# A change to a kernel

A Trainium2 kernel in Tile for eight cores. Each change is traced through the code before it is run; then its result is given, and at the end why.

## The inputs

From the reference program:

~~~python
D_MODEL = 1024
BATCH = 1
SEQ = 512
DEPTH = 1
HEAD_DIM = 64
MIX_WIDTH = D_MODEL
N_GROUPS = 4
GROUP_WIDTH = MIX_WIDTH // N_GROUPS
HEADS_PER_GROUP = GROUP_WIDTH // HEAD_DIM
FOX_HEADS = HEADS_PER_GROUP
MOBA_HEADS = HEADS_PER_GROUP
SB_HEADS = HEADS_PER_GROUP
SWA_HEADS = HEADS_PER_GROUP
SWA_KV_HEADS = SWA_HEADS // 2
SWA_KV_WIDTH = SWA_KV_HEADS * HEAD_DIM
QUERY_BLOCK = 128
MOBA_BLOCK = 256
MOBA_TOPK = 3
MOBA_QUERY_CHUNK = 32
SWA_WINDOW = 128
NUM_BUCKETS = 32
REL_MAX_DISTANCE = 1024
RMS_EPS = 1e-6
FORGET_BIAS_INIT = 2.0
NEG_INF = -1e30
ATTN_SCALE = HEAD_DIM ** -0.5
SPLIT_SIZES = (
    GROUP_WIDTH, GROUP_WIDTH, GROUP_WIDTH, FOX_HEADS, GROUP_WIDTH,
    GROUP_WIDTH, GROUP_WIDTH, GROUP_WIDTH, GROUP_WIDTH,
    GROUP_WIDTH, GROUP_WIDTH, GROUP_WIDTH, GROUP_WIDTH,
    GROUP_WIDTH, SWA_KV_WIDTH, SWA_KV_WIDTH, GROUP_WIDTH,
)
IN_WIDTH = sum(SPLIT_SIZES)
kernel_name = 'hybrid_fox_moba_stickbreak_swa_block'
_drawn_inputs = setup_float32
def setup_float32(seed: int = 0) -> dict:
    key = jax.random.key(0)
    ks = jax.random.split(key, 10)
    x = jax.random.normal(ks[0], (BATCH, SEQ, D_MODEL), jnp.float32)
    norm_gain = 1.0 + 0.02 * jax.random.normal(ks[1], (DEPTH, D_MODEL), jnp.float32)
    w_in = jax.random.normal(ks[2], (DEPTH, D_MODEL, IN_WIDTH), jnp.float32) * D_MODEL ** -0.5
    b_forget = FORGET_BIAS_INIT + 0.1 * jax.random.normal(ks[3], (DEPTH, FOX_HEADS), jnp.float32)
    fox_qk_gain = 1.0 + 0.02 * jax.random.normal(ks[4], (DEPTH, 2, HEAD_DIM), jnp.float32)
    moba_qk_gain = 1.0 + 0.02 * jax.random.normal(ks[5], (DEPTH, 2, HEAD_DIM), jnp.float32)
    swa_qk_gain = 1.0 + 0.02 * jax.random.normal(ks[6], (DEPTH, 2, HEAD_DIM), jnp.float32)
    sinks = 0.5 * jax.random.normal(ks[7], (DEPTH, SWA_HEADS), jnp.float32)
    w_out = jax.random.normal(ks[8], (DEPTH, MIX_WIDTH, D_MODEL), jnp.float32) * MIX_WIDTH ** -0.5
    rel_bias = 0.1 * jax.random.normal(ks[9], (NUM_BUCKETS, MOBA_HEADS + SWA_HEADS), jnp.float32)
    return {'x': x, 'norm_gain': norm_gain, 'w_in': w_in, 'b_forget': b_forget,
            'fox_qk_gain': fox_qk_gain, 'moba_qk_gain': moba_qk_gain, 'swa_qk_gain': swa_qk_gain,
            'sinks': sinks, 'w_out': w_out, 'rel_bias': rel_bias}
def setup_float32(seed=0):
    import zlib
    import numpy as np
    out = dict(_drawn_inputs(seed))
    spreads = {}
    factors = {'norm_gain': 6.858,
     'b_forget': 6.71,
     'fox_qk_gain': 8.0,
     'moba_qk_gain': 8.0,
     'swa_qk_gain': 8.0,
     'sinks': 8.0,
     'rel_bias': 8.0}
    for name, (base, spread) in spreads.items():
        noise = np.random.default_rng([zlib.crc32(name.encode()), seed]).standard_normal(out[name].shape)
        drawn = base * np.exp(spread * noise) if base else spread * noise
        out[name] = __import__('jax').numpy.asarray(drawn.astype(out[name].dtype))
    for name, factor in factors.items():
        out[name] = (out[name] * factor).astype(out[name].dtype)
    return out
def setup_inputs():
    return {k: jnp.asarray(v).astype(jnp.bfloat16) for k, v in setup_float32(0).items()}
~~~

## The kernel

This version passes the check below. Lines that stand in the diff are not repeated here, as marked.

~~~python
import math
import numpy as np
import ml_dtypes
from concourse import mybir, bass
from concourse.libnrt import PhysicalAddress, get_dma_mask_from_physical, logical_to_physical_core_id
from concourse.kernels.custom_comms.operand import DstId, remote_transfer
BF = mybir.dt.bfloat16
F16 = mybir.dt.float16
F32 = mybir.dt.float32
AF = mybir.ActivationFunctionType
OP = mybir.AluOpType
AX = mybir.AxisListType
NEG = -1e30
EPS = 1e-6
def input_shard_spec():
    return {}
def rel_bucket(dist):
    d = np.maximum(dist, 0)
    ratio = np.log(np.maximum(d, 1).astype(np.float32) / np.float32(16)) / np.float32(math.log(64.0))
    large = np.minimum(16 + (ratio * np.float32(16)).astype(np.int32), 31)
    return np.where(d < 16, d, large)
def masks(me, dests, per):
    taken, out = 0, {}
    for pd in sorted(dests, key=lambda d: bin(get_dma_mask_from_physical(me, d)).count("1")):
        free = get_dma_mask_from_physical(me, pd) & ~taken
        mine = [e for e in range(16) if free >> e & 1][:per]
        assert len(mine) == per
        out[pd] = sum(1 << e for e in mine)
        taken |= out[pd]
    return out
def consts():
    p = np.arange(128)[:, None]
    f = np.arange(128)[None, :]
    ident = (p == f).astype(np.float32)
    anti = (p + f == 127).astype(np.float32)
    causal = np.where(f > p, NEG, 0.0)
# ... lines 37 to 50 stand in the diff
    PE, ACT, DVE, POOL, SP = nc.tensor, nc.scalar, nc.vector, nc.gpsimd, nc.sync
    x, W, wout, out = ins["x"], ins["w_in"], ins["w_out"], outs[0]
    GROUPS = [list(range(8))]
    cb_np, oh_np = consts()
    cb_d = nc.inline_tensor(cb_np, name="cb_const")
    oh_d = nc.inline_tensor(oh_np, name="oh_const")
    nc_all = [mybir.EngineType.PE, mybir.EngineType.Activation, mybir.EngineType.DVE, mybir.EngineType.Pool, mybir.EngineType.SP]
# ... lines 58 to 67 stand in the diff
        ow = [T([128, 256], BF, f"o{w}") for w in range(2)]
        def arms():
            for arm in tc.SwitchCoreId([mybir.EngineType.Pool], n=128):
                rank = arm.logical % 8
                ph = [logical_to_physical_core_id(arm.logical - rank + r, arm.node_id_4, trn_type="TRN2") for r in range(8)]
                yield arm.pa.phys, rank, ph
        def send(pd, m, sem, src, dst):
            pa = PhysicalAddress.from_phys(pd)
            return remote_transfer(dst_ids=[DstId(rid=pa.rid, pnc=pa.pnc)], dma_engine_mask=m, remote_sem=sem, src=src, dst=dst)
        with tc.manual_schedule(), tc.collective(replica_groups=GROUPS, shared_outs=[t[:] for t in ya + oa], sems=4) as cc:
            cb = T([128, 5, 128], BF, "cb")
            cbv = cb_d[:, :].rearrange("p (a b) -> p a b", a=5)
            xt = T([128, 4, 1024], BF, "xt")
            for t in range(4):
# ... lines 82 to 97 stand in the diff
            onesb = T([128, 128], BF, "onesb")
            for z in (meanm, meanq, meank):
                DVE.memset(z[:], 0.0)
            DVE.memset(meanm[0:64, 0:64], 1.0 / 64)
            DVE.memset(meanm[64:128, 64:128], 1.0 / 64)
# ... lines 103 to 128 stand in the diff
            kvfix = ty * (h - (h >> 1)) * 64
            seg = {
                ("q", 0): o1 + ty * 2052, ("q", 1): o1 + ty * (3076 - 1028) + 1028,
                ("k", 0): o1 + ty * 2052 + 256, ("k", 1): o1 + ty * (3332 - 1284) + 1284 - kvfix,
                ("v", 0): o1 + ty * 2052 + 512, ("v", 1): o1 + ty * (3460 - 1540) + 1540 - kvfix,
                ("g", 0): o1 + ty * (2820 - 772) + 772, ("g", 1): o1 + ty * (3588 - 1796) + 1796,
            }
            bf_ = T([128, 1], BF, "bfcol")
            sk_ = T([128, 1], BF, "skcol")
            for n in "qkvg":
                for j in range(2):
                    off = nc.s_assert_within(seg[(n, j)], 0, 3844 - 64, skip_runtime_bounds_check_because="column offset of a head")
                    SP.dma_start(out=wr[n][:, :, 64 * j:64 * j + 64], in_=Wv[:, :, bass.ds(off, 64)])
                if n == "v":
                    SP.dma_start(out=wr["v"][:, :, 128:129], in_=Wv[:, :, bass.ds(h + 768, 1)])
# ... lines 144 to 161 stand in the diff
            id16 = T([128, 128], F16, "id16")
            DVE.tensor_copy(id16[:], ident)
            for t in range(4):
                tp = PS(f"tp{t}", BF)
# ... lines 166 to 181 stand in the diff
            ACT.activation(lns[:], ss[:], AF.Ln, scale=1.0 / 1024, bias=epsc[:])
# ... lines 183 to 189 stand in the diff
            def wfold(n):
                cols = 129 if n == "v" else 128
                w16[n] = T([128, 8, cols], F16, "w16" + n)
                for j in range(2):
                    sl = slice(64 * j, 64 * j + 64)
                    DVE.tensor_tensor(w16[n][:, :, sl], wr[n][:, :, sl], gb[:], op=OP.mult)
                if n == "v":
                    DVE.tensor_tensor(w16[n][:, :, 128:129], wr[n][:, :, 128:129], gn[:].unsqueeze(2), op=OP.mult)
# ... lines 198 to 241 stand in the diff
            up32 = T([128, 128], F32, "up32")
            POOL.tensor_copy(up32[:], upper)
            uf = T([128, 4], F32, "uf")
# ... lines 245 to 262 stand in the diff
                def s0(self):
# ... lines 264 to 277 stand in the diff
                    self.pt = PS("pt" + self.tag)
# ... lines 279 to 294 stand in the diff
                    PE.matmul(po[:, sl], lhsT=a, rhs=b, start=n == 0, stop=n == len(ops) - 1)
            def ymul(po, i):
# ... lines 297 to 366 stand in the diff
                    DVE.scalar_tensor_tensor(r3, neg, -1.0, cpad[:, :, 0:1], op0=OP.mult, op1=OP.subtract)
                    DVE.tensor_copy(cpad[:, :, 1:2], r3)
                    DVE.tensor_tensor(cpad[:, :, 2:3], r3, cpad[:, :, 1:2], op=OP.subtract)
                def crows():
                    cr = PS("cr", BF)
# ... lines 372 to 388 stand in the diff
                    PE.matmul(sc[:, S - 128:S], lhsT=ident, rhs=causal, start=False, stop=False)
                    PE.matmul(sc[:, 0:S], lhsT=qf[:, S - 128:S], rhs=kz[0][:, 0:S], start=False, stop=True)
                def mk_unit(j, i):
                    S = 128 * i + 128
# ... lines 393 to 431 stand in the diff
                    return bass.AP(tensor=a.tensor, offset=a.offset + n - 1, ap=[ap[0], [-1, n]])
# ... lines 433 to 509 stand in the diff
                                  start=c == 0, stop=c == 7)
                DVE.tensor_tensor(ow[w][:], op_[:, 0:256], xr[w][:], op=OP.add)
                for me, rank, ph in arms():
                    m = get_dma_mask_from_physical(me, ph[0])
                    m = sum(1 << e for e in [e for e in range(16) if m >> e & 1][:8])
                    cc.remote_dma_fused([send(ph[0], m, cc.sems[2 + w].sem, ow[w][:], oa[w][:, rank, :])])
                    if rank == 0:
                        cc.wait_inc(cc.sems[2 + w], 64, acquire=[oa[w][:]])
        with tc.If(pall == 0):
            for w in (1, 0):
                ov = out[0, 256 * w:256 * w + 256, :].rearrange("(r t) (q j) -> q t r j", r=8, q=4)
                for q in range(4):
                    (SP if q % 2 else ACT).dma_start(out=ov[q], in_=oa[w][32 * q:32 * q + 32])
~~~

## The check

Each version is built for the chip and then run in the instruction-level simulator with its race detector on. The run must end, and the outputs must be finite and agree with the reference within bounds. A version can fail by a data race, a semaphore race, a deadlock, NaN or inf, wrong values, a read of memory that it has not written, or a refusal by the build. The simulator fills memory that was never written with NaN and refuses most reads of bytes that still belong to an earlier tile. Tile gives a tile its slot at its first write; tiles of one tag take their slots in the order in which the code first writes them, while other ready work may be reordered; a deadlock over slots is found when the kernel is built.

## Change 1, to the kernel above

~~~diff
--- before.py
+++ after.py
@@ -37,14 +37,12 @@
     strict = np.where(f >= p, NEG, 0.0)
     upper = (p <= f).astype(np.float32)
     cb = np.concatenate([ident, anti, causal, strict, upper], 1).astype(ml_dtypes.bfloat16)
-    oh = np.zeros((64, 1024), np.float32)
+    oh = np.zeros((64, 2, 640), np.float32)
     for w in range(640):
         d = 511 - w
-        oh[rel_bucket(np.array(d)) if d >= 0 else 32, w] = 1.0 if d >= 0 else NEG
-    for w in range(384):
-        d = 255 - w
+        oh[rel_bucket(np.array(d)) if d >= 0 else 32, 0, w] = 1.0 if d >= 0 else NEG
         ok = 0 <= d < 128
-        oh[rel_bucket(np.array(d)) if ok else 32, 640 + w] = 1.0 if ok else NEG
+        oh[rel_bucket(np.array(d)) if ok else 32, 1, w] = 1.0 if ok else NEG
     return cb, oh.astype(ml_dtypes.bfloat16)
 def kernel(tc, ins, outs):
     nc = tc.nc
@@ -58,10 +56,16 @@
     with tc.sbuf_pool(name="sb", bufs=1) as sb, tc.psum_pool(name="ps", bufs=1) as pp:
         def T(shape, dt, name):
             return sb.tile(shape, dt, name=name)
-        def PS(name, dt=F32, shape=None):
-            return pp.tile(shape or [128, 512 if dt == F32 else 1024], dt, name=name, tag="ps", bufs=7)
-        def PO(name):
-            return pp.tile([128, 512], F32, name=name, tag="po", bufs=1)
+        banks = [pp.tile([128, 512], F32, name=f"bank{i}") for i in range(8)]
+        rot = {"list": [3, 4, 5, 6], "n": 0}
+        def PS(name, dt=F32, bank=None):
+            if bank is None:
+                bank = rot["list"][rot["n"] % len(rot["list"])]
+                rot["n"] += 1
+            ap = banks[bank][:]
+            return ap if dt == F32 else ap.bitcast(dt)
+        def rotate(*order):
+            rot["list"], rot["n"] = list(order), 0
         yw = [T([128, 256], BF, f"y{w}") for w in range(2)]
         ya = [T([128, 8, 32], BF, f"ya{w}") for w in range(2)]
         oa = [T([128, 8, 256], BF, f"oa{w}") for w in range(2)]
@@ -82,16 +86,24 @@
                 (SP if t % 2 == 0 else ACT).dma_start(out=xt[:, t, :], in_=x[0, 128 * t:128 * t + 128, :])
                 if t == 0:
                     ACT.dma_start(out=cb[:, 0, :], in_=cbv[:, 0, :])
-            pall = nc.partition_id()
             gn = T([128, 8], BF, "gn")
-            oh = T([64, 1024], BF, "oh")
+            oh = T([64, 640], BF, "oh")
             relx = T([64, 128], BF, "relx")
             gt = T([128, 128], BF, "gt")
             warm = T([128, 512], BF, "warm")
             DVE.memset(warm[:], 0.0)
+            wp = PS("wp")
+            for _ in range(6):
+                PE.matmul(wp[:], lhsT=warm[:, 0:128], rhs=warm[:], start=True, stop=True)
+            POOL.dma_start(out=gn[:], in_=ins["norm_gain"][0].rearrange("(p k) -> p k", p=128))
             DVE.memset(relx[:], 0.0)
             DVE.memset(relx[32:64, :], 1.0)
             DVE.memset(gt[:], 1.0)
+            ACT.preload_act_table_set("natural_log_exp_and_others")
+            pall = nc.partition_id()
+            ty = pall >> 2
+            h = pall & 3
+            ty1 = nc.s_assert_within(ty, 0, 1, skip_runtime_bounds_check_because="core index is below 8")
             meanm = T([128, 128], BF, "meanm")
             meanq = T([128, 128], BF, "meanq")
             meank = T([128, 128], BF, "meank")
@@ -103,26 +115,28 @@
             DVE.memset(meanq[64:128, 0:64], 1.0 / 64)
             DVE.memset(meank[64:128, 64:128], 1.0 / 64)
             DVE.memset(onesb[:], 1.0)
+            ones16 = T([128, 128], F16, "ones16")
+            DVE.memset(ones16[:], 1.0)
             ones32 = T([128, 128], F32, "ones32")
             DVE.memset(ones32[:], 1.0)
             epsc = T([128, 1], F32, "epsc")
             DVE.memset(epsc[:], EPS)
-            POOL.dma_start(out=gn[:], in_=ins["norm_gain"][0].rearrange("(p k) -> p k", p=128))
             POOL.dma_start(out=relx[0:32, 0:1], in_=ins["rel_bias"][:, bass.ds(pall, 1)])
-            POOL.dma_start(out=oh[:], in_=oh_d[:, :])
+            POOL.dma_start(out=oh[:], in_=oh_d[:, :, :].rearrange("k a b -> k (a b)")[:, bass.ds(ty1 * 640, 640)])
             POOL.dma_start(out=gt[0:2, 0:64], in_=ins["fox_qk_gain"][0])
             POOL.dma_start(out=gt[0:2, 64:128], in_=ins["moba_qk_gain"][0])
             POOL.dma_start(out=gt[2:4, 64:128], in_=ins["swa_qk_gain"][0])
             vz = [T([128, 4, 128], F16, f"vz{j}") for j in range(2)]
             kz = [T([128, 512], F16, f"kz{j}") for j in range(2)]
             cpad = T([128, 4, 128], BF, "cpad")
+            qs = T([128, 512], F16, "qs")
+            qw = T([128, 512], F16, "qw")
             gb = T([128, 8, 64], BF, "gb")
             POOL.tensor_copy(gb[:], gn[:].unsqueeze(2).to_broadcast([128, 8, 64]))
             for z in (*vz, *kz, cpad):
                 POOL.memset(z[:], 0.0)
-            ACT.preload_act_table_set("natural_log_exp_and_others")
-            ty = pall >> 2
-            h = pall & 3
+            POOL.memset(qs[64:128, :], 0.0)
+            POOL.memset(qw[0:64, :], 0.0)
             Wv = W[0].rearrange("(p k) e -> p k e", p=128)
             wr = {n: T([128, 8, 129 if n == "v" else 128], BF, "wr" + n) for n in "qkvg"}
             o1 = h * 64
@@ -144,18 +158,11 @@
                     SP.dma_start(out=bf_[:], in_=ins["b_forget"][0:1, bass.ds(h, 1)].to_broadcast([128, 1]))
                     SP.dma_start(out=sk_[:], in_=ins["sinks"][0:1, bass.ds(h, 1)].to_broadcast([128, 1]))
             SP.dma_start(out=cb[:, 1:5, :], in_=cbv[:, 1:5, :])
+            ext = T([1, 640], BF, "ext")
+            BT = T([128, 512], BF, "BT")
             wo = T([128, 8, 1024], BF, "wo")
-            for a in range(4):
-                SP.dma_start(out=wo[64 * (a % 2):64 * (a % 2) + 64, 4 * (a // 2):4 * (a // 2) + 4, :],
-                             in_=wout[0, 256 * a:256 * a + 256, :].rearrange("(c p) e -> p c e", p=64))
             xr = [T([128, 256], BF, f"xr{w}") for w in range(2)]
-            for w in range(2):
-                for q in range(4):
-                    SP.dma_start(out=xr[w][32 * q:32 * q + 32, :], in_=x[0, bass.ds(pall * 32 + 256 * w, 32), 256 * q:256 * q + 256])
             ident, anti, causal, strict, upper = (cb[:, a, :] for a in range(5))
-            wp = PS("wp")
-            for _ in range(8):
-                PE.matmul(wp[:], lhsT=warm[:, 0:128], rhs=warm[:], start=True, stop=True)
             xT = T([128, 8, 512], BF, "xT")
             ss = T([128, 4], F32, "ss")
             junk = T([128, 1024], BF, "junk")
@@ -166,16 +173,7 @@
                 xv = xt[:, t, :].rearrange("p (d k) -> p k d", k=8)
                 for k in range(8):
                     PE.transpose(tp[:, 128 * k:128 * k + 128], xv[:, k, :], ident)
-                tv = tp[:].rearrange("p (k t) -> p k t", k=8)
-                sl = slice(128 * t, 128 * t + 128)
-                if t < 3:
-                    DVE.tensor_copy(xT[:, :, sl], tv)
-                else:
-                    DVE.tensor_copy(xT[:, 0:5, sl], tv[:, 0:5, :])
-                    ACT.copy(xT[:, 5:8, sl], tv[:, 5:8, :])
-                if t < 2:
-                    ACT.activation(junk[:], xt[:, t, :], AF.Square, accum_out=ss[:, t:t + 1])
-            for t in range(2, 4):
+                DVE.tensor_copy(xT[:, :, 128 * t:128 * t + 128], tp[:].rearrange("p (k t) -> p k t", k=8))
                 ACT.activation(junk[:], xt[:, t, :], AF.Square, accum_out=ss[:, t:t + 1])
             lns = T([128, 4], F32, "lns")
             rr = T([128, 4], F32, "rr")
@@ -183,7 +181,7 @@
             ACT.activation(rr[:], lns[:], AF.Exp, scale=-0.5)
             bt0, bt1 = PS("bt0"), PS("bt1")
             PE.matmul(bt0[:], lhsT=relx[:], rhs=oh[:, 0:512], start=True, stop=True)
-            PE.matmul(bt1[:], lhsT=relx[:], rhs=oh[:, 512:1024], start=True, stop=True)
+            PE.matmul(bt1[:, 0:128], lhsT=relx[:], rhs=oh[:, 512:640], start=True, stop=True)
             gtp = PS("gtp", BF)
             PE.transpose(gtp[:, 0:128], gt[:], ident)
             w16 = {}
@@ -198,44 +196,47 @@
             def projT(n, ks=range(8)):
                 for k in ks:
                     PE.matmul(pj[n][:], lhsT=w16[n][:, k, :], rhs=xT[:, k, :], start=k == 0, stop=k == 7)
-            pj = {"q": PS("pjq")}
+            pj = {"q": PS("pjq", bank=0)}
             qp = pj["q"]
             wfold("q")
             projT("q")
-            ext = T([1, 1024], BF, "ext")
             gc = T([128, 4], F32, "gc")
             DVE.tensor_copy(ext[:, 0:512], bt0[0:1, :])
-            DVE.tensor_copy(ext[:, 512:1024], bt1[0:1, :])
+            DVE.tensor_copy(ext[:, 512:640], bt1[0:1, 0:128])
             DVE.tensor_copy(gc[:], gtp[:, 0:4])
-            BT = T([128, 512], BF, "BT")
-            src = ext[0:1, bass.ds(nc.s_assert_within(ty * 384, 0, 384, skip_runtime_bounds_check_because="ty is 0 or 1"), 512)]
-            ap = [list(q) for q in src.ap]
-            src = bass.AP(tensor=src.tensor, offset=src.offset, ap=[ap[0], [1, 128], [1, 512]])
-            POOL.dma_start(out=BT[:], in_=src)
+            src = ext[0:1, 0:512]
+            src = bass.AP(tensor=src.tensor, offset=src.offset, ap=[list(src.ap[0]), [1, 128], [1, 512]])
+            SP.dma_start(out=BT[:], in_=src)
+            for a in range(4):
+                SP.dma_start(out=wo[64 * (a % 2):64 * (a % 2) + 64, 4 * (a // 2):4 * (a // 2) + 4, :],
+                             in_=wout[0, 256 * a:256 * a + 256, :].rearrange("(c p) e -> p c e", p=64))
+            for w in range(2):
+                for q in range(4):
+                    SP.dma_start(out=xr[w][32 * q:32 * q + 32, :], in_=x[0, bass.ds(pall * 32 + 256 * w, 32), 256 * q:256 * q + 256])
             DVE.tensor_scalar(gc[:, 1:2], gc[:, 1:2], 0.125, None, op0=OP.mult)
             DVE.tensor_scalar(gc[:, 3:4], gc[:, 3:4], 0.125, None, op0=OP.mult)
             sq = T([128, 512], BF, "sqq")
             ACT.activation(sq[:], qp[:], AF.Square)
+            wfold("k")
+            pj["k"] = kp = PS("pjk", bank=1)
+            projT("k", range(6))
+            sk2 = T([128, 512], BF, "sqk")
             ep = T([128, 4], F32, "ep")
+            r64 = T([128, 4], F32, "r64")
             DVE.tensor_scalar(ep[:], ss[:], EPS / 1024, EPS * EPS, op0=OP.mult, op1=OP.add)
-            wfold("k")
-            pj["k"] = kp = PS("pjk")
-            projT("k")
-            sk2 = T([128, 512], BF, "sqk")
+            DVE.tensor_scalar(r64[:], rr[:], 64.0, None, op0=OP.mult)
             de = T([128, 4, 128], BF, "de")
-            dh = T([128, 4, 128], BF, "dh")
-            dl = T([128, 4, 128], BF, "dl")
+            dh = T([128, 4, 128], F16, "dh")
+            for t in range(4):
+                DVE.tensor_scalar(dh[:, t, :], ident, r64[:, t:t + 1], None, op0=OP.mult)
             for t in range(4):
                 DVE.tensor_scalar(de[:, t, :], ident, ep[:, t:t + 1], None, op0=OP.mult)
-            for t in range(4):
-                DVE.tensor_scalar(dh[:, t, :], ident, rr[:, t:t + 1], None, op0=OP.mult)
-                DVE.scalar_tensor_tensor(dl[:, t, :], ident, rr[:, t:t + 1], dh[:, t, :], op0=OP.mult, op1=OP.subtract)
             wfold("v")
             rp = PS("rp")
-            PE.matmul(rp[:], lhsT=onesb[:], rhs=dh[:].rearrange("p a b -> p (a b)"), start=True, stop=False)
-            PE.matmul(rp[:], lhsT=onesb[:], rhs=dl[:].rearrange("p a b -> p (a b)"), start=False, stop=True)
+            PE.matmul(rp[:], lhsT=ones16[:], rhs=dh[:].rearrange("p a b -> p (a b)"), start=True, stop=True)
+            projT("k", range(6, 8))
             rT = T([128, 512], F32, "rT")
-            ACT.copy(rT[:], rp[:])
+            ACT.activation(rT[:], rp[:], AF.Copy, scale=1.0 / 64)
             ACT.activation(sk2[:], kp[:], AF.Square)
             bf32 = T([128, 1], F32, "bf32")
             POOL.tensor_copy(bf32[:], bf_[:])
@@ -245,18 +246,16 @@
             gate = T([128, 512], F32, "gate")
             gg = T([128, 512], F32, "gg")
             qf = T([128, 512], F16, "qf")
+            cl = T([128, 512], F32, "cl")
             def2 = de[:].rearrange("p a b -> p (a b)")
             def proj_v(t, vp):
                 o = vp[:, 256 * (t % 2):256 * (t % 2) + 129]
                 for k in range(8):
                     PE.matmul(o, lhsT=xT[:, k, 128 * t:128 * t + 128], rhs=w16["v"][:, k, :], start=k == 0, stop=k == 7)
-            def evac_v(t, vp, eng=None):
+            def evac_v(t, vp):
                 for j in range(2):
                     src = vp[:, 256 * (t % 2) + 64 * j:256 * (t % 2) + 64 * j + 64]
-                    if eng is ACT:
-                        ACT.activation(vz[j][:, t, 64 * j:64 * j + 64], src, AF.Copy, scale=rr[:, t:t + 1])
-                    else:
-                        DVE.tensor_scalar(vz[j][:, t, 64 * j:64 * j + 64], src, rr[:, t:t + 1], None, op0=OP.mult)
+                    DVE.tensor_scalar(vz[j][:, t, 64 * j:64 * j + 64], src, rr[:, t:t + 1], None, op0=OP.mult)
             class Soft:
                 def __init__(self, tag, i, lo, hi, n, score, head):
                     self.tag, self.i, self.lo, self.hi, self.n, self.score, self.head = tag, i, lo, hi, n, score, head
@@ -264,14 +263,14 @@
                     self.sc = PS("sc" + self.tag)
                     self.score(self.sc, self.i)
                 def s1(self):
-                    t, w = self.tag, self.hi - self.lo
-                    self.nm = T([128, 1], F32, "nm" + t)
-                    v = self.sc[:, self.lo:self.hi]
-                    DVE.tensor_reduce(self.nm[:], v, axis=AX.X, op=OP.max, negate=True)
-                    self.P = T([128, w], F16, "P" + t)
+                    self.nm = T([128, 1], F32, "nm" + self.tag)
+                    DVE.tensor_reduce(self.nm[:], self.sc[:, self.lo:self.hi], axis=AX.X, op=OP.max, negate=True)
+                def s2(self):
+                    t = self.tag
+                    self.P = T([128, self.hi - self.lo], F16, "P" + t)
                     self.rs = T([128, 1], F32, "rs" + t)
-                    ACT.activation(self.P[:], v, AF.Exp, bias=self.nm[:], accum_out=self.rs[:])
-                def s2(self):
+                    ACT.activation(self.P[:], self.sc[:, self.lo:self.hi], AF.Exp, bias=self.nm[:], accum_out=self.rs[:])
+                def s3(self):
                     DVE.reciprocal(self.rs[:], self.rs[:])
                     self.dg = T([128, 128], F16, "dg" + self.tag)
                     DVE.tensor_scalar(self.dg[:], id16[:], self.rs[:], None, op0=OP.mult)
@@ -279,16 +278,14 @@
                     for j in range(self.n // 128):
                         sl = slice(128 * j, 128 * j + 128)
                         PE.matmul(self.pt[:, sl], lhsT=self.P[:, sl], rhs=self.dg[:], start=True, stop=True)
-                def s3(self):
+                def s4(self):
                     self.T = T([128, self.n], F16, "ptT" + self.tag)
                     evac(self.pt, self.T, self.n)
             def evac(pt, ptT, n):
-                if n >= 256:
-                    m = n // 2
+                m = {512: 256, 384: 128, 256: 128, 128: 0}[n]
+                if m:
                     DVE.tensor_copy(ptT[:, 0:m], pt[:, 0:m])
-                    ACT.copy(ptT[:, m:n], pt[:, m:n])
-                else:
-                    DVE.tensor_copy(ptT[:], pt[:, 0:n])
+                ACT.copy(ptT[:, m:n], pt[:, m:n])
             def pv(po, i, ops):
                 sl = slice(128 * i, 128 * i + 128)
                 for n, (a, b) in enumerate(ops):
@@ -297,70 +294,81 @@
                 sl = slice(128 * i, 128 * i + 128)
                 w, r = i // 2, 128 * (i % 2)
                 DVE.tensor_tensor(yw[w][:, r:r + 128], po[:, sl], gate[:, sl], op=OP.mult)
-            def pipeline(units, done, hooks={}):
-                N = len(units)
-                units[0].s0()
-                for n in range(N + 3):
+            def exchange(w):
+                for me, rank, ph in arms():
+                    mk_ = masks(me, ph, 2)
+                    cc.remote_dma_fused([send(pd, mk_[pd], cc.sems[w].sem, yw[w][:, 32 * r:32 * r + 32], ya[w][:, rank, :])
+                                         for r, pd in enumerate(ph)])
+            class Pipe:
+                def __init__(self, units, done, hooks={}):
+                    self.u, self.done, self.hooks = units, done, hooks
+                def start(self):
+                    for n in range(min(2, len(self.u))):
+                        self.u[n].s0()
+                    self.u[0].s1()
+                    self.u[0].s2()
+                def step(self, n):
+                    u, N = self.u, len(self.u)
+                    if n + 2 < N:
+                        u[n + 2].s0()
                     if n + 1 < N:
-                        units[n + 1].s0()
+                        u[n + 1].s1()
+                        u[n + 1].s2()
+                    if n < N:
+                        u[n].s3()
+                    if n in self.hooks:
+                        self.hooks[n]()
                     if 1 <= n <= N:
-                        units[n - 1].s2()
+                        self.done(u[n - 1])
                     if n < N:
-                        units[n].s1()
-                    if 1 <= n <= N:
-                        units[n - 1].s3()
-                    if n in hooks:
-                        hooks[n]()
-                    if 2 <= n <= N + 1:
-                        done(units[n - 2])
+                        u[n].s4()
+            st_a, st_b = {}, {}
+            rsq = T([128, 512], F32, "rsq")
+            rsk = T([128, 512], F32, "rsk")
+            po = PS("po", bank=7)
             with tc.If(pall < 4) as cmp:
-                rsq = T([128, 512], F32, "rsq")
-                rsk = T([128, 512], F32, "rsk")
-                mq = PS("mq")
+                rotate(3, 4, 5, 6, 7, 3, 4, 5, 6, 0, 1, 5, 3, 4, 2, 6, 0, 1, 5, 3, 4, 2)
+                mq, mk = PS("mq"), PS("mk")
+                vp0, vp1 = PS("vp0"), PS("vp1")
                 PE.matmul(mq[:], lhsT=onesb[:], rhs=def2, start=True, stop=False)
                 PE.matmul(mq[:], lhsT=meanm[:], rhs=sq[:], start=False, stop=True)
-                vp0 = PS("vp0")
+                PE.matmul(mk[:], lhsT=onesb[:], rhs=def2, start=True, stop=False)
                 proj_v(0, vp0)
-                proj_v(1, vp0)
-                mk = PS("mk")
-                PE.matmul(mk[:], lhsT=onesb[:], rhs=def2, start=True, stop=False)
                 PE.matmul(mk[:], lhsT=meanm[:], rhs=sk2[:], start=False, stop=True)
                 for m, r_ in ((mq, rsq), (mk, rsk)):
                     ACT.activation(r_[:], m[:], AF.Ln)
                     ACT.activation(r_[:], r_[:], AF.Exp, scale=-0.5)
-                vp1 = PS("vp1")
-                proj_v(2, vp1)
-                proj_v(3, vp1)
+                for t in range(1, 4):
+                    proj_v(t, (vp0, vp1)[t // 2])
                 wfold("g")
-                evac_v(0, vp0)
-                evac_v(1, vp0)
                 DVE.scalar_tensor_tensor(qf[:], qp[:], gc[:, 0:1], rsq[:], op0=OP.mult, op1=OP.mult)
                 for t in range(4):
                     vp = (vp0, vp1)[t // 2]
                     DVE.tensor_scalar(uf[:, t:t + 1], vp[:, 256 * (t % 2) + 128:256 * (t % 2) + 129], rr[:, t:t + 1], bf32[:],
                                       op0=OP.mult, op1=OP.add)
+                evac_v(0, vp0)
+                evac_v(1, vp0)
                 au = T([128, 4], F32, "au")
                 ACT.activation(au[:], uf[:], AF.Abs)
                 ACT.activation(au[:], au[:], AF.Exp, scale=-1.0)
                 ACT.activation(au[:], au[:], AF.Ln, bias=1.0)
                 DVE.scalar_tensor_tensor(kz[1][64:128, :], kp[64:128, :], gc[64:128, 1:2], rsk[64:128, :], op0=OP.mult, op1=OP.mult)
                 lf = T([128, 4], F32, "lf")
+                pre = T([128, 5], F32, "pre")
+                DVE.memset(pre[:], 0.0)
                 DVE.scalar_tensor_tensor(lf[:], uf[:], 0.0, au[:], op0=OP.min, op1=OP.subtract)
-                evac_v(2, vp1)
-                evac_v(3, vp1)
-                pj["g"] = gp = PS("pjg")
-                projT("g", range(4))
+                DVE.tensor_tensor_scan(pre[:, 1:5], lf[:], lf[:], 0.0, op0=OP.add, op1=OP.bypass)
+                pj["g"] = gp = PS("pjg", bank=2)
                 def moba(sc, i):
                     S = 128 * i + 128
                     PE.matmul(sc[:, 0:S], lhsT=anti, rhs=BT[:, 384 - 128 * i:512], start=True, stop=False)
                     PE.matmul(sc[:, 0:S], lhsT=qf[:, S - 128:S], rhs=kz[1][:, 0:S], start=False, stop=True)
                 cp = PS("cp")
-                PE.matmul(cp[:, 0:4], lhsT=up32[:], rhs=lf[:], start=True, stop=False)
-                for t in range(1, 4):
-                    PE.matmul(cp[:, t:4], lhsT=ones32[:], rhs=lf[:, 0:4 - t], start=False, stop=t == 3)
                 crow = T([128, 512], BF, "crow")
                 res = T([128, 4], F32, "res")
-                def pieces():
+                def cumsum():
+                    PE.matmul(cp[:, 0:4], lhsT=up32[:], rhs=lf[:], start=True, stop=False)
+                    PE.matmul(cp[:, 0:4], lhsT=ones32[:], rhs=pre[:, 0:4], start=False, stop=True)
                     neg = cp[:, 0:4].unsqueeze(2)
                     r3 = res[:].unsqueeze(2)
                     DVE.tensor_scalar(cpad[:, :, 0:1], neg, -1.0, None, op0=OP.mult)
@@ -372,17 +380,6 @@
                     for t in range(4):
                         PE.transpose(cr[:, 128 * t:128 * t + 128], cpad[:, t, :], ident)
                     DVE.tensor_copy(crow[:], cr[:, 0:512])
-                cl = T([128, 512], F32, "cl")
-                def gates1():
-                    projT("g", range(4, 8))
-                    DVE.tensor_tensor(gg[:], gp[:], rT[:], op=OP.mult)
-                    POOL.tensor_scalar(cl[:], gg[:], -80.0, None, op0=OP.max)
-                def gates2():
-                    ACT.activation(cl[:], cl[:], AF.Exp, scale=-1.0)
-                    ACT.activation(cl[:], cl[:], AF.Ln, bias=1.0)
-                    ACT.activation(cl[:], cl[:], AF.Exp, scale=-1.0)
-                    POOL.tensor_tensor(gate[:], gg[:], cl[:], op=OP.mult)
-                po = PO("po_b")
                 def fox(sc, i):
                     S = 128 * i + 128
                     PE.matmul(sc[:, 0:S], lhsT=onesb[:], rhs=crow[:, 0:S], start=True, stop=False)
@@ -393,39 +390,56 @@
                     return Soft(f"{'fm'[j]}{i}", i, 0, S, S, moba if j else fox, j)
                 units = [mk_unit(j, i) for j, i in ((1, 3), (1, 2), (0, 3), (0, 2), (1, 1), (1, 0), (0, 1), (0, 0))]
                 prev = {}
-                def done(u):
+                def done_b(u):
                     if u.head == 1:
                         prev[u.i] = u
                         return
                     pv(po, u.i, [(vz[x.head][:, b, :], x.T[:, 128 * b:128 * b + 128]) for x in (prev[u.i], u) for b in range(u.i + 1)])
                     ymul(po, u.i)
-                def first():
-                    pieces()
-                    DVE.scalar_tensor_tensor(kz[0][0:64, :], kp[0:64, :], gc[0:64, 1:2], rsk[0:64, :], op0=OP.mult, op1=OP.mult)
-                    crows()
-                    gates1()
-                pipeline(units, done, {0: first, 2: gates2})
+                def gate1():
+                    DVE.tensor_tensor(gg[:], gp[:], rT[:], op=OP.mult)
+                    DVE.tensor_scalar(cl[:], gg[:], -80.0, None, op0=OP.max)
+                    ACT.activation(cl[:], cl[:], AF.Exp, scale=-1.0)
+                    ACT.activation(cl[:], cl[:], AF.Ln, bias=1.0)
+                    ACT.activation(cl[:], cl[:], AF.Exp, scale=-1.0)
+                    POOL.tensor_tensor(gate[:], gg[:], cl[:], op=OP.mult)
+                pb = Pipe(units, done_b, {1: gate1})
+                pb.u[0].s0()
+                pb.u[1].s0()
+                cumsum()
+                projT("g", range(4))
+                evac_v(2, vp1)
+                evac_v(3, vp1)
+                pb.u[0].s1()
+                pb.u[0].s2()
+                DVE.scalar_tensor_tensor(kz[0][0:64, :], kp[0:64, :], gc[0:64, 1:2], rsk[0:64, :], op0=OP.mult, op1=OP.mult)
+                pb.u[1].s1()
+                pb.u[1].s2()
+                crows()
+                projT("g", range(4, 8))
+                pb.u[2].s0()
+                pb.u[0].s3()
+                pb.u[0].s4()
+                for n in range(1, 5):
+                    pb.step(n)
             with cmp.Else():
-                ACT.preload_act_table_set("sigmoid_and_others")
-                rsa = T([128, 512], F32, "rsa")
-                DVE.scalar_tensor_tensor(qf[0:64, :], qp[0:64, :], 0.125, rT[0:64, :], op0=OP.mult, op1=OP.mult)
-                vp0 = PS("vp0")
-                proj_v(0, vp0)
-                proj_v(1, vp0)
-                wfold("g")
-                evac_v(0, vp0)
-                evac_v(1, vp0)
-                DVE.tensor_tensor(kz[0][0:64, :], kp[0:64, :], rT[0:64, :], op=OP.mult)
+                rotate_b = dict(rot)
+                rotate(3, 4, 5, 6, 5, 3, 7, 0, 1, 6, 5, 3, 2, 4, 0, 1, 6, 3, 5)
+                vp0, vp1 = PS("vp0"), PS("vp1")
+                DVE.scalar_tensor_tensor(qs[0:64, :], qp[0:64, :], 0.125, rT[0:64, :], op0=OP.mult, op1=OP.mult)
                 ma = PS("ma")
                 PE.matmul(ma[:], lhsT=onesb[:], rhs=def2, start=True, stop=False)
                 PE.matmul(ma[:], lhsT=meanq[:], rhs=sq[:], start=False, stop=False)
+                proj_v(0, vp0)
                 PE.matmul(ma[:], lhsT=meank[:], rhs=sk2[:], start=False, stop=True)
+                ACT.activation(rsq[:], ma[:], AF.Ln)
+                ACT.activation(rsq[:], rsq[:], AF.Exp, scale=-0.5)
+                ACT.preload_act_table_set("sigmoid_and_others")
+                DVE.tensor_tensor(kz[0][0:64, :], kp[0:64, :], rT[0:64, :], op=OP.mult)
                 bsw = T([128, 257], BF, "bsw")
                 POOL.tensor_copy(bsw[:, 0:256], BT[:, 256:512])
                 POOL.tensor_copy(bsw[:, 256:257], sk_[:])
                 sg = T([128, 512], F32, "sg")
-                po = PO("po_a")
-                DVE.memset(qf[64:128, :], 0.0)
                 def rev(t, n):
                     a = t[:, 0:n]
                     ap = [list(q) for q in a.ap]
@@ -433,77 +447,109 @@
                 class Stick:
                     def __init__(self, i):
                         self.i, self.S = i, 128 * i + 128
-                    def s0(self):
+                    def score(self):
                         i, S = self.i, self.S
                         self.sc = PS(f"zc{i}")
-                        PE.matmul(self.sc[:, 0:S], lhsT=qf[:, S - 128:S], rhs=kz[0][:, 0:S], start=True, stop=False)
+                        PE.matmul(self.sc[:, 0:S], lhsT=qs[:, S - 128:S], rhs=kz[0][:, 0:S], start=True, stop=False)
                         PE.matmul(self.sc[:, S - 128:S], lhsT=ident, rhs=strict, start=False, stop=True)
-                    def s1(self):
-                        i, S = self.i, self.S
-                        keep = T([128, S], F32, f"keep{i}")
-                        ACT.activation(keep[:], self.sc[:, 0:S], AF.Sigmoid, scale=-1.0)
-                        C = T([128, S + 1], F32, f"C{i}")
-                        POOL.memset(C[:, S:S + 1], 1.0)
-                        DVE.tensor_tensor_scan(rev(C, S), rev(keep, S), rev(keep, S), 1.0, op0=OP.mult, op1=OP.bypass)
-                        self.aa = T([128, S], F16, f"aa{i}")
-                        (POOL if i >= 2 else DVE).tensor_tensor(self.aa[:], C[:, 1:S + 1], C[:, 0:S], op=OP.subtract)
-                    def s2(self):
+                    def sig(self):
+                        self.keep = T([128, self.S], F32, f"keep{self.i}")
+                        ACT.activation(self.keep[:], self.sc[:, 0:self.S], AF.Sigmoid, scale=-1.0)
+                        self.C = T([128, self.S + 1], F32, f"C{self.i}")
+                        POOL.memset(self.C[:, self.S:self.S + 1], 1.0)
+                    def scan(self):
+                        S, C = self.S, self.C
+                        DVE.tensor_tensor_scan(rev(C, S), rev(self.keep, S), rev(self.keep, S), 1.0, op0=OP.mult, op1=OP.bypass)
+                        self.aa = T([128, S], F16, f"aa{self.i}")
+                        (POOL if self.i >= 2 else DVE).tensor_tensor(self.aa[:], C[:, 1:S + 1], C[:, 0:S], op=OP.subtract)
+                    def flip(self):
                         self.pt = PS(f"apt{self.i}", F16)
                         for b in range(self.i + 1):
                             PE.transpose(self.pt[:, 128 * b:128 * b + 128], self.aa[:, 128 * b:128 * b + 128], id16[:])
-                    def s3(self):
+                    def out(self):
                         self.T = T([128, self.S], F16, f"aptT{self.i}")
-                        ACT.copy(self.T[:], self.pt[:, 0:self.S])
+                        DVE.tensor_copy(self.T[:], self.pt[:, 0:self.S])
                 def swa(sc, i):
                     lo = 128 if i == 0 else 0
                     k0 = 128 * (i - 1) + lo
                     PE.matmul(sc[:, lo:257], lhsT=anti, rhs=bsw[:, lo:257], start=True, stop=False)
                     PE.matmul(sc[:, lo:256], lhsT=qw[:, 128 * i:128 * i + 128], rhs=kz[1][:, k0:128 * i + 128], start=False, stop=True)
-                sticks = [Stick(i) for i in (3, 2, 1, 0)]
-                qw = T([128, 512], F16, "qw")
-                POOL.memset(qw[0:64, :], 0.0)
-                for st in sticks[:2]:
-                    st.s0()
-                for st in sticks[:2]:
-                    st.s1()
-                vp1 = PS("vp1")
-                proj_v(2, vp1)
-                proj_v(3, vp1)
-                for st in sticks[2:]:
-                    st.s0()
-                for st in sticks[2:]:
-                    st.s1()
-                pj["g"] = gp = PS("pjg")
-                projT("g")
-                evac_v(2, vp1)
-                evac_v(3, vp1)
-                DVE.tensor_tensor(gg[:], gp[:], rT[:], op=OP.mult)
-                ACT.activation(sg[:], gg[:], AF.Sigmoid)
-                POOL.tensor_tensor(gate[:], gg[:], sg[:], op=OP.mult)
-                ACT.preload_act_table_set("natural_log_exp_and_others")
-                ACT.activation(rsa[:], ma[:], AF.Ln)
-                ACT.activation(rsa[:], rsa[:], AF.Exp, scale=-0.5)
-                for st in sticks:
-                    st.s2()
-                    st.s3()
-                DVE.scalar_tensor_tensor(qw[64:128, :], qp[64:128, :], gc[64:128, 2:3], rsa[0:64, :], op0=OP.mult, op1=OP.mult)
-                DVE.scalar_tensor_tensor(kz[1][64:128, :], kp[64:128, :], gc[64:128, 3:4], rsa[64:128, :], op0=OP.mult, op1=OP.mult)
-                def done(u):
+                s3_, s2_, s1_, s0_ = sticks = [Stick(i) for i in (3, 2, 1, 0)]
+                swas = [Soft(f"w{i}", i, 128 if i == 0 else 0, 257, 128 if i == 0 else 256, swa, 1) for i in (3, 2, 1, 0)]
+                def done_a(u):
                     i = u.i
                     st = sticks[3 - i]
                     nb = u.n // 128
                     pv(po, i, [(vz[0][:, b, :], st.T[:, 128 * b:128 * b + 128]) for b in range(i + 1)]
                        + [(vz[1][:, i - nb + 1 + b, :], u.T[:, 128 * b:128 * b + 128]) for b in range(nb)])
                     ymul(po, i)
-                pipeline([Soft(f"w{i}", i, 128 if i == 0 else 0, 257, 128 if i == 0 else 256, swa, 1) for i in (3, 2, 1, 0)], done)
-            for w in (1, 0):
-                for me, rank, ph in arms():
-                    mk_ = masks(me, ph, 2)
-                    cc.remote_dma_fused([send(pd, mk_[pd], cc.sems[w].sem, yw[w][:, 32 * r:32 * r + 32], ya[w][:, rank, :])
-                                         for r, pd in enumerate(ph)])
+                proj_v(1, vp0)
+                s3_.score()
+                wfold("g")
+                DVE.scalar_tensor_tensor(qw[64:128, :], qp[64:128, :], gc[64:128, 2:3], rsq[0:64, :], op0=OP.mult, op1=OP.mult)
+                DVE.scalar_tensor_tensor(kz[1][64:128, :], kp[64:128, :], gc[64:128, 3:4], rsq[64:128, :], op0=OP.mult, op1=OP.mult)
+                s3_.sig()
+                proj_v(2, vp1)
+                s2_.score()
+                s2_.sig()
+                proj_v(3, vp1)
+                evac_v(0, vp0)
+                evac_v(1, vp0)
+                s1_.score()
+                s0_.score()
+                s1_.sig()
+                s0_.sig()
+                s3_.scan()
+                pj["g"] = gp = PS("pjg", bank=2)
+                projT("g")
+                s2_.scan()
+                swas[0].s0()
+                swas[1].s0()
+                s3_.flip()
+                DVE.tensor_tensor(gg[:], gp[:], rT[:], op=OP.mult)
+                ACT.activation(sg[:], gg[:], AF.Sigmoid)
+                ACT.preload_act_table_set("natural_log_exp_and_others")
+                POOL.tensor_tensor(gate[:], gg[:], sg[:], op=OP.mult)
+                swas[0].s1()
+                swas[0].s2()
+                swas[1].s1()
+                swas[1].s2()
+                s2_.flip()
+                s1_.scan()
+                s3_.out()
+                evac_v(2, vp1)
+                evac_v(3, vp1)
+                swas[2].s0()
+                swas[0].s3()
+                s2_.out()
+                swas[0].s4()
+                pa = Pipe(swas, done_a)
+                s0_.scan()
+                pa.step(1)
+                s1_.flip()
+                s0_.flip()
+                pa.u[3].s1()
+                pa.u[3].s2()
+                s1_.out()
+                s0_.out()
+                pa.done(pa.u[1])
+            exchange(1)
+            with tc.If(pall < 4) as cmp:
+                rotate_a = dict(rot)
+                rot.update(rotate_b)
+                for n in range(5, 9):
+                    pb.step(n)
+            with cmp.Else():
+                rot.update(rotate_a)
+                for n in (2, 3):
+                    pa.u[n].s3()
+                    pa.u[n].s4()
+                for n in (2, 3):
+                    pa.done(pa.u[n])
+            exchange(0)
             for w in (1, 0):
                 cc.wait_inc(cc.sems[w], 16, acquire=[ya[w][:]])
-                op_ = PS(f"op{w}")
+                op_ = PS(f"op{w}", bank=6 if w else 0)
                 for c in range(8):
                     for q in range(4):
                         PE.matmul(op_[32 * q:32 * q + 32, 0:256], lhsT=ya[w][:, c, :], rhs=wo[:, c, 256 * q:256 * q + 256],
~~~

### Trace

1. The diff, hunk by hunk:
 - `oh` becomes [64, 2, 640], one 640-column plane per core type.
 - `PS`/`PO` over the tags "ps" and "po" become eight fixed `banks`, with a rotating list and pinned banks.
 - Setup moves `pall`, `gn`'s DMA and the table preload. `oh` is loaded at `ty1 * 640`. `ones16`, `qs` and `qw` are new.
 - `wo` and `xr` loads go after `BT`, which moves from POOL to SP.
 - `bt1` and `ext` shrink to 128 and 640 columns.
 - `rT` comes from one fp16 diagonal scaled by 64.
 - `projT("k")` is split.
 - `Soft` gains a stage, `evac` changes its split, and `Pipe` replaces `pipeline`.
 - Both branches are reordered, and `pre` comes from a scan.
 - `exchange(1)` goes between two `tc.If`s and `exchange(0)` after them. `op_` is pinned to banks 6 and 0.

2. Bias table. The old type 1 read `ext` from 384; for f >= 256 that is column 640 + p + f - 256 with d = 255 - (p + f - 256) = 511 - p - f. The new plane 1 at w = p + f has d = 511 - w, the same. `bsw` uses only `BT[:, 256:512]`. Bounds: the `oh` slice ends at 640 + 640 = 1280, the row's length. The `BT` source reaches 127 + 511 = 638 < 640, and all 640 are written from `bt0` and `bt1[0:1, 0:128]`. Closed.

3. PSUM capacity: eight [128, 512] fp32 tiles are 8 x 2 KiB = 16 KiB, all of PSUM. Each carries its own name, as the `T` tiles do under `bufs=1`. No slot is ever handed over, so the question becomes one of program order: does any `PS` name rebind a bank whose old contents are read later? Tile orders same-bank accesses, but cannot save data overwritten in program order.

4. Before the branches (list 3,4,5,6): wp 3, tp0 4, tp1 5, tp2 6, tp3 3, bt0 4, bt1 5, gtp 6, rp 3; qp 0, kp 1, po 7. Each tp is copied to `xT` in its own trip. rp needs tp3 read: it is. bt0, bt1 and gtp are copied to `ext` and `gc` before the branches. Closed.

5. Cores below 4, list 3,4,5,6,7,3,4,5,6,0,1,5,3,4,2,6,0,1,5,3,4,2.
 - mq 3 (rp read by `rT`), mk 4, vp0 5, vp1 6, cp 7, u0.sc 3, u1.sc 4 (`rsq`, `rsk` made).
 - cr 5: `evac_v(0..1)` and the `uf` reads came before. u2.sc 6: `evac_v(2..3, vp1)` came before. u0.pt 0: `qf` has taken qp.
 - step 1: u3.sc 1, with kp read by both `kz` writes; u1.pt 5, after `crow`'s copy.
 - step 2: u4.sc 3, u2.pt 4, whose scores were consumed in `s2`.
 - step 3: u5.sc 2, gp read by `gate1` in step 1; u3.pt 6.
 - step 4: u6.sc 0, u0.pt evacuated; u4.pt 1, u3.sc consumed in step 2.
 That is 18 entries. cp shares bank 7 with po, but `cumsum()` reads cp long before step 3's first `pv`.

6. The remaining trips after `rot.update(rotate_b)`. `rotate_b = dict(rot)` is taken before the Else calls `rotate`, which binds a new list, so n = 18 survives. Step 5: u7.sc 5, u5.pt 3. Step 6: u6.pt 4. Step 7: u7.pt 2, u5.sc consumed in step 4. Step 8: only `done(u7)`. 22 entries used of 22. Every bank is free when taken.

7. Other cores, list 3,4,5,6,5,3,7,0,1,6,5,3,2,4,0,1,6,3,5. vp0 3, vp1 4, ma 5, zc3 6. zc2 5: ma was read by the Ln. zc1 3: `evac_v(0..1, vp0)` precedes it. zc0 7: read by `s0_.sig()` before any `pv`. w3.sc 0 and w2.sc 1: qp and kp were read by `qw` and `kz[1]`. apt3 6, apt2 5 after their sigmoids. w1.sc 3 after `s1_.sig()`. w3.pt 2 after `gg`. w0.sc 4 after `evac_v(2..3)`. w2.pt 0, apt1 1 after `swas[1].s2()`. apt0 6 after `s3_.out()`. Resumed: w1.pt 3, w0.pt 5 after `s2_.out()`. 19 of 19. Closed.

8. Accumulation groups now interleave: does a `start` clear another open group's bits? By the Trainium skill's PSUM page, `first_mm` clears its whole bank in the written quadrants. k stays open in bank 1 while rp uses 3. mk (4) or ma (5) is open while `proj_v(0)` uses 5 or 3 respectively, so mk in 4 against vp0 in 5, and ma in 5 against vp0 in 3. g is open in 2 while cr goes to 5, and scores had 3 and 4. None of these open groups shares its bank with another. `projT("k", range(6))` starts at k == 0 and `range(6, 8)` stops at 7. Inside po each `pv` finishes before the next starts, and cleared bits leave data alone.

9. Is y complete at `exchange(1)`? `yw[1]` needs i = 3 and 2. Lower cores: `done(u2)` in step 3 gives 3, `done(u3)` in step 4 gives 2; T tiles come from `s4` in steps 2 and 3, and `gate` from step 1. Upper cores: `pa.step(1)` does i = 3, using `s3_.out()` and `swas[0].s4()`; `pa.done(pa.u[1])` does i = 2 after `u[1].s4`. i = 1 and 0 follow in the second If, before `exchange(0)`. `s1_.out()` and `s0_.out()` precede it.

10. Semaphores: each of 8 senders raises `cc.sems[w]` with a two-engine mask, 8 x 2 = 16, against `wait_inc(cc.sems[w], 16)`. w 0 and 1 remain distinct. No core waits between the two exchanges, so no peer cycle arises. Output sends keep sems 2 and 3.

11. Queue order. SP now issues `BT`, waiting on `ext`, before `wo` and `xr`. `ext` needs bt0/bt1, `relx`, `oh` (POOL) and DVE/PE work that uses earlier loads of `xt`, `wr["q"]` and `cb`. Nothing ahead of `ext` needs `wo` or `xr`. No cycle.

12. New arithmetic. `dh` is fp16 of 64 * rr, about 64 for unit-variance x; ones16 times a diagonal gives one nonzero term, and scale 1/64 restores it. Rounding is near 2^-12 relative, smaller than bf16 steps elsewhere. `pre[:, 1:5]` is the running sum of `lf`: the scan with `OP.add`, `OP.bypass` follows the form of the product scan. `pre[:, 0:4]` is [0, l0, l0+l1, l0+l1+l2], what the three removed matmuls added. Agreed.

13. Operands and first reads. `qs`: rows 64-127 by POOL memset, 0-63 by DVE. `qw`: rows 0-63 by memset, 64-127 from `rsq[0:64]`, which both branches write. `kz` halves are zeroed. Could zero times NaN appear? No unwritten rows remain. POOL's new operands are all SBUF; `cl` from `gg` moved to DVE. `evac` with n = 128 gives m = 0, so ACT copies all 128 columns.

14. Activation sets: Ln and Exp for `rsq` precede the sigmoid preload; five sigmoids follow; the natural-log set returns before `swas[0].s2()`. The second If enters with that set on both paths. Closed.

15. Tiles written in one If and read in the next (`u[2].P`, `u[5].P`) have their own names in a pool opened outside; `yw` already crossed an If's end in the same way. What the builder does with waits across the two Ifs is not printed.

16. No fault was found. The riskiest access is zc0 and cp in bank 7 with po; it closes on `s0_.sig()` and `cumsum()` preceding the first `pv`. The residual doubt is step 15. The forecast is a pass.

Verdict before the run: it passes the check (chance of passing: 82 in 100).

### Result

The version passed the check.

## Why change 1 passed

A near version produced NaN or inf:

~~~text
concourse.bass_interp.WorkerFailure: Worker process crashed during simulation: 1 (exit code 1), 2 (exit code 1), 3 (exit code 1), 4 (exit code 1), 5 (exit code 1), 6 (exit code 1), 7 (exit code 1), 8 (exit code 1)
Worker 1 raised bass_rust.NonfiniteError: the PE array's copy of I-513's weights has 6112 nonfinite elements, 37.3046875%
(The other workers' errors are in this exception's `raised`, and on stderr.)
~~~

From that version to this one (the hunks that bear on the fault; 2 others are left out):

~~~diff
--- before.py
+++ after.py
@@ -328,4 +328,5 @@
             po = PS("po", bank=7)
             with tc.If(pall < 4) as cmp:
+                rotate(3, 4, 5, 6, 7, 3, 4, 5, 6, 0, 1, 5, 3, 4, 2, 6, 0, 1, 5, 3, 4, 2)
                 mq, mk = PS("mq"), PS("mk")
                 vp0, vp1 = PS("vp0"), PS("vp1")
@@ -346,4 +347,6 @@
                     DVE.tensor_scalar(uf[:, t:t + 1], vp[:, 256 * (t % 2) + 128:256 * (t % 2) + 129], rr[:, t:t + 1], bf32[:],
                                       op0=OP.mult, op1=OP.add)
+                evac_v(0, vp0)
+                evac_v(1, vp0)
                 au = T([128, 4], F32, "au")
                 ACT.activation(au[:], uf[:], AF.Abs)
@@ -406,4 +409,6 @@
                 cumsum()
                 projT("g", range(4))
+                evac_v(2, vp1)
+                evac_v(3, vp1)
                 pb.u[0].s1()
                 pb.u[0].s2()
@@ -412,6 +417,4 @@
                 pb.u[1].s2()
                 crows()
-                for t in range(4):
-                    evac_v(t, (vp0, vp1)[t // 2])
                 projT("g", range(4, 8))
                 pb.u[2].s0()
@@ -421,4 +424,6 @@
                     pb.step(n)
             with cmp.Else():
+                rotate_b = dict(rot)
+                rotate(3, 4, 5, 6, 5, 3, 7, 0, 1, 6, 5, 3, 2, 4, 0, 1, 6, 3, 5)
                 vp0, vp1 = PS("vp0"), PS("vp1")
                 DVE.scalar_tensor_tensor(qs[0:64, :], qp[0:64, :], 0.125, rT[0:64, :], op0=OP.mult, op1=OP.mult)
@@ -489,10 +494,10 @@
                 s2_.sig()
                 proj_v(3, vp1)
+                evac_v(0, vp0)
+                evac_v(1, vp0)
                 s1_.score()
                 s0_.score()
                 s1_.sig()
                 s0_.sig()
-                evac_v(0, vp0)
-                evac_v(1, vp0)
                 s3_.scan()
                 pj["g"] = gp = PS("pjg", bank=2)
@@ -513,8 +518,8 @@
                 s1_.scan()
                 s3_.out()
+                evac_v(2, vp1)
+                evac_v(3, vp1)
                 swas[2].s0()
                 swas[0].s3()
-                evac_v(2, vp1)
-                evac_v(3, vp1)
                 s2_.out()
                 swas[0].s4()
~~~

`banks` are eight permanent tiles, so a bank taken again by `PS` has no slot to wait for. For accesses to one bank Tile keeps program order only, so each old bank's last read of any columns must be written above the next user's first write to them. That rule follows from the code.

The easiest break was `vp0`/`vp1`. Here, on cores below 4, `vp0` is bank 5 and `vp1` bank 6. `evac_v(0, vp0)` and `evac_v(1, vp0)` stand before `cr` (bank 5), and `evac_v(2, vp1)` and `evac_v(3, vp1)` before `u2.sc` (bank 6).

The near version had no branch `rotate`, so the four-bank list ran on: mq 4, mk 5, vp0 6, vp1 3, cp 4, u0.sc 5, u1.sc 6, cr 3. Its evacuations came after `crows()`. `evac_v(1, vp0)` therefore read columns 256 to 383 of u1's scores, the masked diagonal block, holding about -1e30 where f > p, and wrote it to fp16 `vz` as -inf.

For `vz[1]` the columns are f = 64 to 127, and the masked count is 64 + ... + 127 = 6112, or 37.3046875% of 16384: the message's figure. `pv` loads `vz` as weights, head 1 first, so I-513 is very likely `vz[1][:, 1, :]`. In the other branch the same count, run on over the 18 entries of the first, puts vp0 in bank 6, and s2_'s scores took that bank likewise before `evac_v(0, vp0)`; those workers' messages are not printed.

On a chip. No chip run of this version is shown, and a pass in the simulator leaves that open.

The trace in hindsight. Step 5 decided the case, with step 7 for the other cores. They walked the rotation lists entry by entry (22, the last four of them in step 6, and 19, recounted and right) and placed each evacuation before its bank's next user. Step 3 asked the right question, and the near version's message confirms that it was the live risk. One remark in step 1 is false, without effect on the verdict: `qw` is not new, since the old Else already made it and zeroed its rows 0 to 63; the change only moves it up into the setup. Step 15 rested on unprinted builder behaviour; the pass settles that tiles and waits may cross the two `tc.If` blocks here. Step 16 named bank 7 as the riskiest reuse; the near version broke at `vp0` instead, which steps 5 and 7 had also closed.

To carry over. When pooled PSUM tiles are replaced by permanent banks handed out by a hand-written rotation, list every bank's users in program order on each branch and check that the last read of each stands above the next user's first write.
